# A change to a kernel

A Trainium2 kernel in raw Bass. Each change is traced through the code before it is run; then its result is given, and at the end why.

## The inputs

From the reference program:

~~~python
D_MODEL = 1024
BATCH = 1
SEQ = 256
DEPTH = 1
RET_HEADS = 8
RET_DK = 64
RET_DV = 128
DN_HEADS = 8
DN_DK = 128
DN_DV = 128
CHUNK = 128
SHORT_CONV = 4
FFN_CONV = 3
D_FF = 2816
ROPE_BASE = 10000.0
EPS = 1e-6
GN_EPS = 1e-5
RET_QK = RET_HEADS * RET_DK
RET_V = RET_HEADS * RET_DV
DN_QK = DN_HEADS * DN_DK
DN_V = DN_HEADS * DN_DV
SPLITS = (RET_QK, RET_QK, RET_V, RET_V, DN_QK, DN_QK, DN_V, DN_V, DN_HEADS, DN_HEADS, D_MODEL, D_MODEL)
D_IN = sum(SPLITS)
DN_CONV_CH = 2 * DN_QK + DN_V
DEPTH_2 = 2
N_META = 16
N_MIXERS = 2
EXPAND = 2
D_INNER = EXPAND * D_MODEL
RMS_EPS = 1e-6
N_RWKV_LAYERS = (DEPTH_2 + 1) // 2
N_MLA_LAYERS = DEPTH_2 // 2
RWKV_HEAD = 64
RWKV_HEADS = D_INNER // RWKV_HEAD
DECAY_LORA = 64
AAA_LORA = 64
RWKV_WIDTHS = (D_INNER, D_INNER, D_INNER, D_INNER, DECAY_LORA, AAA_LORA)
N_LERP = len(RWKV_WIDTHS)
RWKV_IN = sum(RWKV_WIDTHS)
GN_EPS_2 = 64e-5
MLA_HEADS = 16
QK_NOPE = 128
QK_ROPE = 64
V_HEAD = 128
Q_LORA = 512
KV_LORA = 256
Q_BLOCK = 128
def setup_inputs(seed=0):
    out = dict(first_inputs(seed))
    for name, value in second_inputs(seed + 1).items():
        if name != "x":
            out[name + "_2"] = value
    return out
def setup_inputs(seed=0):
    import zlib
    import numpy as np
    out = dict(_drawn_inputs(seed))
    spreads = {}
    factors = {'ffn_conv_b': 3.617,
     'rwkv_k_k_2': 3.21,
     'rwkv_ln_w_2': 2.977,
     'mla_q_norm_2': 5.043,
     'mla_kv_norm_2': 3.786,
     'rwkv_ln_b_2': 3.705}
    for name, (base, spread) in spreads.items():
        noise = np.random.default_rng([zlib.crc32(name.encode()), seed]).standard_normal(out[name].shape)
        drawn = base * np.exp(spread * noise) if base else spread * noise
        out[name] = __import__('jax').numpy.asarray(drawn.astype(out[name].dtype))
    for name, factor in factors.items():
        out[name] = (out[name] * factor).astype(out[name].dtype)
    return out
~~~

## The kernel

This version passes the check below. Parts that the changes do not touch are left out, as marked.

~~~python
from contextlib import ExitStack
import numpy as np
import concourse.bass as bass
from concourse import mybir
F32 = mybir.dt.float32
F32R = mybir.dt.float32r
ALU = mybir.AluOpType
ACT = mybir.ActivationFunctionType
AX_X = mybir.AxisListType.X
P = 128
D = 1024
DT = D // P
# ... lines 13 to 21 left out
PAIRS = RH // 2
RCH = [(0, META), (META, CH), (META + CH, CH)]
INNER = 2048
IT = INNER // P
# ... lines 26 to 41 left out
UB = 8
HALVES = 3
# ... lines 44 to 46 left out
GATES_WHOLE = 4
# ... lines 48 to 229 left out
def build(nc, xT, metaT, wstream, vecs, consts, decays, wdbda, wlora, gains, out):
    ctx = ExitStack()
    with ctx:
# ... lines 233 to 235 left out
        def S(name):
            if name not in sems:
                sems[name] = ctx.enter_context(nc.semaphore(name))
            return sems[name]
# ... lines 240 to 252 left out
        with ExitStack() as over_arena:
# ... lines 254 to 256 left out
            w_lo1 = part("w_lo1", [P, HALVES, UB * P])
            part("up_to_cols", [P, AT_COLS - AT_SCORES - HALVES * UB * P], F32)
            in_lo = part("in_lo", [P, DT, T1])
            w_hi1 = part("w_hi1", [P, HALVES, UB * P])
        with ExitStack() as over_arena:
            part("arena_start", [P, FFN_END], F32)
            w_hi2, w_lo2 = part("w_hi2", [P, HALVES, UB * P]), part("w_lo2", [P, HALVES, UB * P])
            u_hi, u_lo = part("u_hi", [P, DT, T1]), part("u_lo", [P, DT, T1])
            prod_hi, prod_lo = part("prod_hi", [P, FT, T1]), part("prod_lo", [P, FT, T1])
        with ExitStack() as over_arena:
            part("up_to_w_hi3", [P, W_HI_RW + HALVES * UB * P], F32)
# ... lines 268 to 275 left out
        with ExitStack() as over_arena:
# ... lines 277 to 279 left out
            w_hi_rw = part("w_hi_rw", [P, HALVES, UB * P])
            part("up_to_xg_lo", [P, XG_LO - W_HI_RW - HALVES * UB * P], F32)
# ... lines 282 to 297 left out
        raw = area(0, 24, T1 + 3)
# ... lines 299 to 316 left out
        decay_parts = [area(AT_SCORES + HALVES * UB * P, 3, T1), area(AT_COLS + DT * T1 + HALVES * UB * P, 2, T1),
# ... lines 318 to 354 left out
        yo = area(W_HI_RW + HALVES * UB * P, PAIRS, T2)
# ... lines 356 to 403 left out
        vt = area(taken[0], 3, INNER)
# ... lines 405 to 448 left out
        unit_start = list(range(4 * DT, 64, UB)) + list(range(128, 384, UB))
        first_units = len(unit_start)
        ffn_block = int(starts[92])
        ffn_units = ((2 * FT - UP_EARLY) * DT + DT * FT) // UB
        unit_start += [ffn_block + (UP_EARLY + i) * UB for i in range(ffn_units)]
        up_units = first_units + 2 * FT - UP_EARLY
        ffn_end = len(unit_start)
        rw_block = ffn_block + (UP_EARLY + ffn_units) * UB
        unit_start += [rw_block + i * UB for i in range(GATES_WHOLE, GATES_FIRST)]
        unit_start += [rw_block + (i + 1) * UB for i in range(GATES_FIRST, PAIRS + 3 * PAIRS)]
        rw_pairs, rw_end = ffn_end + PAIRS - GATES_WHOLE, len(unit_start)
        assert rw_block % CB == 0 and HALF_RING[0] * CB > rw_block and rw_end % 2 == 0
        head_block = NBLOCKS - 8 * IT - 4 * UB * (AH // 2)
        mla_block = head_block - (DT + 4 * DT + 4 * UB)
        unit_start += list(range(mla_block, NBLOCKS, UB))
        head_unit = rw_end + (head_block - mla_block) // UB
        out_unit = len(unit_start) - 8 * IT // UB
        assert head_block % CB == 0 and ffn_end % 2 == 0 and mla_block % UB == 0
        unit_at = {b: i for i, b in enumerate(unit_start)}
        def units_ahead(block):
            return min(rw_end + max(block - mla_block, 0) // UB + HALVES, len(unit_start))
        def down_units(b):
            return min(up_units + 3 + FT * (b + 1) // UB, ffn_end)
        def ends_output(i):
            end = unit_start[i] + UB
# ... lines 474 to 478 left out
        end_of_unit = [ends_output(i) for i in range(len(unit_start))]
# ... lines 480 to 483 left out
        def unit(i):
            at = ring_at(unit_start[i])
            whole = ring[:, at:at + UB * P]
            if i >= ffn_end:
                return whole, w_hi_rw[:, i % HALVES, :], ring_lo[:, at:at + UB * P], unit_start[i] // CB
            hi, lo = (w_hi1, w_lo1) if i < first_units else (w_hi2, w_lo2)
            return whole, hi[:, i % HALVES, :], lo[:, i % HALVES, :], unit_start[i] // CB
        def split_lo(engine, ops, i, signal):
            whole, hi, lo, c = unit(i)
            wait_loaded(engine, c)
            engine.wait_ge(S("w_hi_ready"), i + 1)
            ops.tensor_tensor(lo, whole, hi.bitcast(F32), ALU.subtract).then_inc(S(signal), 1)
        @block.sync
        def _(sp):
# ... lines 498 to 501 left out
            for c in range(NCHUNKS):
# ... lines 503 to 506 left out
                if last is not None and last * CB in unit_at and unit_at[last * CB] < ffn_end:
                    sp.wait_ge(S("w_lo_even"), unit_at[last * CB] // 2 + 1)
                    sp.wait_ge(S("w_lo_odd"), unit_at[last * CB] // 2 + 1)
# ... lines 510 to 524 left out
            for t in range(2):
                for half in range(2):
                    sp.wait_ge(S("h_tile"), 4 * DT + 2 * t + half + 1)
# ... lines 528 to 531 left out
        def _(pe):
            blk = [0]
            pn = [0]
# ... lines 535 to 544 left out
            def free_bank():
                if pn[0] >= 2:
                    pe.wait_ge(S("proj_taken"), pn[0] - 1)
                b = bank[pn[0] % 2]
                pn[0] += 1
# ... lines 550 to 557 left out
            def project_split(x_hi, x_lo, kt, signal=None, base=0, T=T1):
                b = free_bank()
                for k in range(kt):
                    j = (blk[0] - unit_start[0]) % UB
                    i = unit_at[blk[0] - j]
                    if j == 0:
                        pe.wait_ge(S(("w_lo_even", "w_lo_odd")[i % 2]), i // 2 + 1)
# ... lines 565 to 627 left out
            def ret_fill(slot):
                while ret_filled[0] < ret_fill_end(slot):
# ... lines 630 to 674 left out
            def dn_fill(upto):
                while dn_filled[0] < upto:
# ... lines 677 to 835 left out
            def fill(upto):
                while filled[0] < upto:
# ... lines 838 to 857 left out
                    else:
                        i, x = unit_at[blk[0] - k], {R_K: 0, R_R: 1, R_V: 2}[j]
                        if k == 0:
                            pe.wait_ge(S(("w_lo_even", "w_lo_odd")[i % 2]), i // 2 + 1)
# ... lines 862 to 871 left out
            def fill_out(n):
                for t, k, ends in out_blocks[outs_filled[0]:outs_filled[0] + n]:
                    if t < 2 and k == 0:
                        pe.wait_ge(S("proj_taken"), pn[0] - 1 + t)
# ... lines 876 to 952 left out
            pe.wait_ge(S("rw_zeroed"), 3)
            fill(RW_AHEAD)
            for p in range(PAIRS):
# ... lines 956 to 963 left out
                if p == PAIRS - 1:
                    assert pn[0] % 2 == 1
# ... lines 966 to 1040 left out
            pe.wait_ge(S("proj_taken"), pn[0] + 1)
# ... lines 1042 to 1050 left out
            pn[0] += 8
# ... lines 1052 to 1063 left out
            raw = pn[0]
            pe.wait_ge(S("lat_ready"), 1)
            norm(2, T2)
            for m in range(4):
                project_split(vg_hi[:, :, META:], vg_lo[:, :, META:], DT)
                if m == 0:
                    pe.wait_ge(S("proj_taken"), raw)
                    nc.tensor.matmul(bank[3][:, 0:T2], C("perm"), kr[:, 0, :], start=True, stop=True).then_inc(S("swapped"), 1)
            pe.wait_ge(S("mla_lo"), DT + 2)
            for g in range(4):
                i = unit_at[blk[0]]
                blk[0] += UB
                pe.wait_ge(S(("w_lo_even", "w_lo_odd")[i % 2]), i // 2 + 1)
                for a, n in RCH:
                    b = free_bank()
                    for k in range(2):
                        w_hi, w_lo = [x[:, 512 * k:512 * k + 512] for x in unit(i)[1:3]]
                        c_hi, c_lo = ckvn_hi[:, k, a:a + n], ckvn_lo[:, k, a:a + n]
                        nc.tensor.matmul(b[0:n, :], c_hi, w_hi, start=k == 0, stop=False)
                        nc.tensor.matmul(b[0:n, :], c_lo, w_hi, start=False, stop=False)
                        ins = nc.tensor.matmul(b[0:n, :], c_hi, w_lo, start=False, stop=k == 1)
                    ins.then_inc(S("proj_done"), 1)
                if g == 0:
                    pe.wait_ge(S("lat_ready"), 2)
                    norm(4, T1, 2)
            pe.wait_ge(S("kr_ready"), 1)
            for t in range(2):
                span = slice(META + t * P, META + (t + 1) * P)
                nc.tensor.transpose(bank[3][:, t * P:(t + 1) * P], sd[:, span], C("ident"))
                for k in range(DT):
                    ins = nc.tensor.transpose(bank[4 + 2 * t + k // 4][:, k % 4 * P:k % 4 * P + P], h[:, k, span], C("ident"))
# ... lines 1095 to 1105 stand in the diff
                    .then_inc(S("swapped"), 1)
            def project_k_q_k(pair):
                project_split(ckvn_hi, ckvn_lo, 2, T=T2)
                project_split(q_hi, q_lo, 4)
                project_split(ckvn_hi, ckvn_lo, 2, T=T2)
                in_ready[pair] = pn[0]
            def project_gate():
                project_split(vg_hi[:, :, META:], vg_lo[:, :, META:], DT)
            def scores(pair):
                pe.wait_ge(S("proj_taken"), in_ready[pair])
                pe.wait_ge(S("qr_ready"), pair + 1)
                if pair >= 1:
                    pe.wait_ge(S("at_masked"), 2 * pair)
                first, second = (0, 0, META + CH), (META + CH, P, T2)
                def plain(j, at, q0, nk, **kw):
                    return nc.tensor.matmul(bank[3 + j][:, at:at + nk], hin[:, j, 0, q0:q0 + P], hin[:, j, 1, 0:nk], **kw)
                def rotary(j, at, q0, nk, **kw):
                    r = slice(64 * j, 64 * j + 64)
                    return nc.tensor.matmul(bank[3 + j][:, at:at + nk], qr[r, pair % 2, 2, q0:q0 + P], kr[r, 1, 0:nk], **kw)
                for j in range(2):
                    plain(j, *first, start=True, stop=False)
                for j in range(2):
                    rotary(j, *first, start=False, stop=True)
                for j in range(2):
                    rotary(j, *second, start=True, stop=False)
                for j in range(2):
                    plain(j, *second, start=False, stop=True).then_inc(S("at_scores"), 1)
            def transpose_probs(hd):
                p = pr[:, hd % 2, :]
                pe.wait_ge(S("at_probs"), hd + 1)
# ... lines 1136 to 1141 left out
            def values(hd):
                pb = hd % 2
                pe.wait_ge(S("at_pT_taken"), hd + 1)
                if hd >= 1:
                    pe.wait_ge(S("at_o_taken"), hd)
                v = slice(hd * P, (hd + 1) * P)
                nc.tensor.matmul(bank[7][:, 0:T1], vt[:, 1, v], pT[:, pb, 0:T1], start=True, stop=False)
                nc.tensor.matmul(bank[7][:, P:T1], vt[:, 2, v], pT[:, pb, T1:3 * P], start=False, stop=False)
                nc.tensor.matmul(bank[7][:, 0:T1], vt[:, 0, v], pT[:, pb, 3 * P:], start=False, stop=True)\
                    .then_inc(S("at_o"), 1)
            def project_out(first, last):
                for n in range(first, last):
                    i = unit_at[blk[0]]
                    blk[0] += UB
                    half = n // 8
                    if n == 0:
                        pe.wait_ge(S("at_masked"), AH)
                    if n == 8:
                        pe.wait_ge(S("proj_taken"), pn[0])
                    pe.wait_ge(S(("w_lo_even", "w_lo_odd")[i % 2]), i // 2 + 1)
                    for j in range(2):
                        k = 2 * (n % 8) + j
                        if half == 0:
                            pe.wait_ge(S("mla_lo"), 2 + 4 + DT + k + 1)
                        w_hi, w_lo = [x[:, 512 * j:512 * j + 512] for x in unit(i)[1:3]]
                        for t in range(2):
                            tok = slice(t * P, (t + 1) * P)
                            b = last_bank[half][t]
                            nc.tensor.matmul(b[:, :], om_hi[:, k, tok], w_hi, start=k == 0, stop=False)
                            nc.tensor.matmul(b[:, :], om_lo[:, k, tok], w_hi, start=False, stop=False)
# ... lines 1172 to 1188 stand in the diff
                if more:
                    swap_q(pair + 1, raw)
                transpose_probs(b)
                if more:
                    project_k_q_k(pair + 1)
                else:
                    project_out(0, 1)
                values(b)
                if more:
                    project_gate()
            project_out(1, 16)
            assert blk[0] == NBLOCKS
        @block.scalar
        def _(act):
            taken_n = [0]
            parts_done = [0]
            chain = [0]
            def link(ins):
                chain[0] += 1
                ins.then_inc(S("act_chain"), 1)
                act.wait_ge(S("act_chain"), chain[0])
            def take(out, func=ACT.Copy, rows_=slice(0, P), n=T1, **kw):
                i = taken_n[0]
                taken_n[0] += 1
                act.wait_ge(S("proj_done"), i + 1 + parts_done[0])
                nc.scalar.activation(out, bank[i % 2][rows_, 0:n], func, **kw).then_inc(S("proj_taken"), 1)
            norm_n = [0]
            def norm_square(src, slot, T):
                nc.scalar.activation(sq[:, slot, 0:T], src, ACT.Square).then_inc(S("norm_sq"), 1)
            def norm_root(T, width):
# ... lines 1219 to 1222 left out
            def norm_of_h(base, T):
                for t in range(DT):
                    if base is not None:
                        act.wait_ge(S("h_tile"), base + t + 1)
# ... lines 1227 to 1229 left out
            def split_hi(upto):
                while split[0] < min(upto, len(unit_start)):
                    i = split[0]
                    split[0] += 1
                    whole, hi, _, c = unit(i)
                    wait_loaded(act, c)
                    if i >= HALVES:
                        act.wait_ge(*unit_used(i - HALVES))
                    nc.scalar.activation(hi, whole, ACT.Copy).then_inc(S("w_hi_ready"), 1)
            def root_table():
                nc.scalar.activation(eps_col(3), eps_col(0), ACT.Sqrt)
            def take_for_sum(outs, base):
                root_table()
                for b in range(DT + 1):
                    if b < DT:
                        if base:
                            split_hi(down_units(b))
                        take(outs[:, b, :])
                    if b >= 1:
                        act.wait_ge(S("h_tile"), base + b)
# ... lines 1250 to 1252 left out
                split_hi(first_units + 2)
# ... lines 1254 to 1264 left out
            nc.scalar.activation(sd[:, 0:1], raw[:, 0, 0:1], ACT.Sqrt)
# ... lines 1266 to 1276 left out
            split_hi(HALVES)
            act.wait_ge(S("vec_loaded"), 16)
            act.wait_ge(S("con_loaded"), 16)
            for b in range(2, 8):
                if b >= 4:
                    split_hi(b - 4 + HALVES)
                take(qkraw[:, b, :])
            for g in range(2):
                for t in range(2):
                    take(vtok[:, t, g * 512:(g + 1) * 512], n=512)
                if g == 0:
                    split_hi(4 + HALVES)
            def take_conv(b):
# ... lines 1290 to 1292 left out
                nc.scalar.activation(raw[:, b, 3:], bank[i % 2][:, 0:T1], ACT.Copy)
# ... lines 1294 to 1300 left out
            for b in range(24):
                split_hi(4 + b + HALVES)
# ... lines 1303 to 1305 left out
            for b in range(8):
                split_hi(min(28 + b + HALVES, first_units))
# ... lines 1308 to 1321 left out
            def ret_take(slot):
                while (ret_took[0] + 1) * DT <= ret_fill_end(slot):
# ... lines 1324 to 1368 left out
            def dn_take(upto):
                while (dn_took[0] + 1) * DT <= upto:
# ... lines 1371 to 1457 left out
            for m in range(2, FT):
                n = first_units + 2 * m - UP_EARLY
                split_hi(n + 3)
# ... lines 1461 to 1466 left out
                split_hi(n + 4)
# ... lines 1468 to 1471 left out
            split_hi(up_units + 3)
# ... lines 1473 to 1475 left out
            for b in range(DT):
                split_hi(down_units(b))
# ... lines 1478 to 1481 left out
                act.wait_ge(S("h_tile"), DT + b + 1)
# ... lines 1483 to 1496 left out
            split_hi(ffn_end + 1)
# ... lines 1498 to 1504 left out
            split_hi(ffn_end + HALVES)
# ... lines 1506 to 1512 left out
            for g in range(PAIRS):
# ... lines 1514 to 1522 left out
                if g < PAIRS - 1:
                    split_hi(ffn_end + max(HALVES, g))
# ... lines 1525 to 1557 left out
            def take_until(n):
                while took[0] < outs_at(n):
# ... lines 1560 to 1606 left out
            def split_rw(q, j):
                split_hi(min(rw_pairs + 3 * q + {R_K: 0, R_R: 1, R_V: 2}[j] + 1, rw_end))
            act.wait_ge(S("half_bias_ready"), 1)
            act.wait_ge(S("rw_zeroed"), 3)
# ... lines 1611 to 1655 left out
                        nc.scalar.activation(T0[:, 0:META], bank[3][:, 2 * P:2 * P + META], ACT.Copy)
                    nc.scalar.activation(Tr, bank[3][:, 0:2 * P].rearrange("p (a b) -> p a b", a=2), ACT.Copy)\
                        .then_inc(S("rw_t_taken"), 1)
                    keep_even(p, l)
                    if l + 1 < LEVELS:
                        pack(p, l + 1)
                    if p >= 1 and l % 2 == 1:
                        chain_z(p - 1, (l - 1) // 2)
                    take_until(fill_end(p, f"y{l}"))
                    if l == 2:
                        split_rw(p + 2, R_K)
                    if l == 3 and p + 1 < PAIRS:
                        exponentials(p + 1)
                    if l == 5:
                        split_rw(p + 2, R_R)
                    if p >= 1 and l % 2 == 1:
                        chain_sa(p - 1, (l - 1) // 2)
                    take_until(fill_end(p, f"delta{l}"))
                if p >= 1:
                    take_ys(p - 1)
            square(PAIRS - 2)
            deviation(PAIRS - 2)
            for c in range(3):
                chain_z(PAIRS - 1, c)
                chain_sa(PAIRS - 1, c)
            take_ys(PAIRS - 1)
            square(PAIRS - 1)
            deviation(PAIRS - 1)
            act.wait_ge(S("rw_pair_done"), PAIRS)
            parts_done[0] = OUT_PARTS
# ... lines 1686 to 1693 stand in the diff
                act.wait_ge(S("h_tile"), 3 * DT + t + 2)
                for i in (t, t + 1):
                    nc.scalar.activation(vg[:, i, :], h[:, i, :], ACT.Copy, scale=V("norm_pre_2", 8 + i)).then_inc(S("hg_ready"), 1)
                for i in (t, t + 1):
                    norm_square(h[:, i, :], i, T2)
# ... lines 1699 to 1704 stand in the diff
                act.wait_ge(S("lat_ready"), n)
                nc.scalar.activation(out, mean, ACT.Sqrt).then_inc(S("norm_sd"), 1)
            root_of(1, root_v, mean_v)
            split_ahead()
            take(kr[:, 0, :], n=T2)
            root_of(2, root_k, mean_k)
            for b in range(4):
                split_ahead()
                take_and_square(cq[:, b, :], 2 + b, T=T1)
                if b == 1:
                    for t in range(2):
                        act.wait_ge(S("cq_ready"), t + 1)
                        nc.scalar.activation(ckvn_hi[:, t, :], ckvn[:, t, :], ACT.Copy).then_inc(S("mla_hi"), 1)
            act.wait_ge(S("rw_zeroed"), 4)
            for g in range(4):
                for t, (_, n) in enumerate(RCH):
                    split_ahead()
                    take(vt[0:n, t, g * 512:(g + 1) * 512], rows_=slice(0, n), n=512)
                if g == 0:
                    root_of(3, root_q[:, 0:T1], mean_q[:, 0:T1])
                if g == 1:
# ... lines 1726 to 1734 stand in the diff
                for out, n in ((hin[:, 0, 1, :], T2), (hin[:, 1, 0, 0:T1], T1), (hin[:, 1, 1, :], T2)):
                    split_ahead()
                    take(out, n=n)
            def take_gate(hd):
                split_ahead()
                if hd >= 2:
                    act.wait_ge(S("at_o_taken"), hd - 1)
                i = taken_n[0]
                taken_n[0] += 1
                act.wait_ge(S("proj_done"), i + 1 + parts_done[0])
                nc.scalar.activation(hin[:, hd % 2, 2, 0:T1], bank[i % 2][:, 0:T1], ACT.Copy).then_inc(S("proj_taken"), 1)
            def tanh_gate(hd):
                act.wait_ge(S("at_scaled"), hd + 1)
                if hd >= 1:
                    act.wait_ge(S("at_gated"), hd)
                nc.scalar.activation(atanh, hin[:, hd % 2, 2, 0:T1], ACT.Tanh, scale=0.5).then_inc(S("at_tanh"), 1)
            def exponential(hd):
                pb = hd % 2
                act.wait_ge(S("at_max"), hd + 1)
                for i, cut in enumerate((slice(0, META + CH), slice(META + CH, SCORES))):
                    ins = nc.scalar.activation(pr[:, pb, cut], pr[:, pb, cut], ACT.Exp, scale=SCALE_A, bias=nm[:, pb, 2 + i:3 + i],
                                               accum_out=nm[:, pb, 4 + i:5 + i])
                ins.then_inc(S("at_exp"), 1)
            def take_pT(hd):
                pb = hd % 2
                act.wait_ge(S("at_pT"), hd + 1)
                nc.scalar.activation(pT[:, pb, 0:3 * P], bank[6][:, 0:3 * P], ACT.Copy)
                nc.scalar.activation(pT[:, pb, 3 * P:], bank[5][:, 0:T1], ACT.Copy).then_inc(S("at_pT_taken"), 1)
# ... lines 1763 to 1784 stand in the diff
                take_pT(b)
                if more:
                    round_out(a)
                    take_k_q_k(pair + 1)
                    take_gate(b)
            tanh_gate(AH - 1)
            round_out(AH - 1)
            split_hi(out_unit + 8 + 2)
            first_out = taken_n[0] + parts_done[0]
            for half in range(2):
                act.wait_ge(S("proj_done"), first_out + 4 * half + 4)
                for t in range(2):
                    if t:
                        act.wait_ge(S("proj_taken"), taken_n[0] + 2 * half + 1)
                    ins = nc.scalar.activation(sqf[:, 512 * t:512 * t + 512], last_bank[half][t][:, :], ACT.Square,
                                               accum_out=nm[:, half, t:t + 1])
                    ins.then_inc(S("norm_sq"), 1)
                if half == 0:
                    root_table()
                    split_hi(len(unit_start))
            act.wait_ge(S("norm_sq"), SQUARES + 4)
            act.wait_ge(S("at_max"), AH + 1)
            for t in range(2):
                ins = nc.scalar.activation(nm[:, 0, 4 + t:5 + t], nm[:, 1, t:t + 1], ACT.Sqrt, bias=nm[:, 0, 2 + t:3 + t], scale=1.0 / D)
            ins.then_inc(S("norm_sd"), 1)
        @block.vector
        def _(dve):
            chain = [0]
            V_ = nc.vector
            def link(ins):
# ... lines 1815 to 1828 left out
            V_.memset(raw[:, :, 0:3], 0.0).then_inc(S("raw_zeroed"), 1)
# ... lines 1830 to 1836 left out
            def split_even(upto):
                while 2 * evens[0] < min(upto, len(unit_start)):
                    split_lo(dve, V_, 2 * evens[0], "w_lo_even")
                    evens[0] += 1
            both = [first_units]
            def split_both(upto):
                while both[0] < upto:
                    split_lo(dve, V_, both[0], ("w_lo_even", "w_lo_odd")[both[0] % 2])
# ... lines 1845 to 1880 left out
            for s, first in enumerate(CONV_FROM):
# ... lines 1882 to 1884 left out
                for n, tap in enumerate((0, 1, 2)):
                    split_even(min(ahead + 2 * n + 2, first_units))
                    for b in range(8):
                        w = V("dn_conv_w", tap * 24 + first + b)
                        src, dst = raw[:, 8 * s + b, tap:tap + T1], conv[:, 8 * s + b, :]
# ... lines 1890 to 1962 left out
                link(V_.tensor_tensor(Ea, ATd, over(C("pair"), 4), ALU.mult))
# ... lines 1964 to 2006 left out
            def add_to_h(outs, first, base):
                for b in range(DT):
# ... lines 2009 to 2011 left out
                    V_.tensor_tensor(h[:, b, META:], h[:, b, META:], outs[:, b, :], ALU.add).then_inc(S("h_tile"), 1)
# ... lines 2013 to 2025 left out
                else:
                    dve.wait_ge(S("h_tile"), DT)
# ... lines 2028 to 2104 left out
            def final_norm(t):
                dve.wait_ge(S("norm_mix"), 3)
                V_.scalar_tensor_tensor(out=h[:, t, META:], in0=h[:, t, META:], scalar=V("g_final", t), in1=sd1,
                                        op0=ALU.mult, op1=ALU.mult).then_inc(S("h_tile"), 1)
# ... lines 2109 to 2169 left out
            def lower_rw(q, j):
                split_both(min(rw_pairs + 3 * q + {R_K: 0, R_R: 1, R_V: 2}[j] + 1, rw_end))
# ... lines 2172 to 2278 left out
                            V_.tensor_tensor(U0[p % 2][0:META, :, 8:], odd, delta, ALU.subtract)
                        else:
                            V_.tensor_tensor(after(U0p[(l + 1) % 2][0:META], l, 1), halves(odd, l), halves(delta, l), ALU.subtract)
                    odd, delta = Up[l % 2][:, 1], bank[4][:, 0:2 * P].rearrange("p (g n) -> p g n", g=4)
                    if l == LEVELS - 1:
                        ins = V_.tensor_tensor(Ur[p % 2][:, :, 64:], odd, delta, ALU.subtract)
                    else:
                        ins = V_.tensor_tensor(after(Up[(l + 1) % 2], l, 1), halves(odd, l), halves(delta, l), ALU.subtract)
                    ins.then_inc(S("rw_step"), 1)
                    if p >= 1 and l in (2, 4):
                        chain_state(p - 1, l // 2 - 1)
                    if ahead and l == 1:
                        feats_sums(p + 1)
                    elif ahead and l == 2:
                        feats_decay(p + 1)
                    elif ahead and l == 3:
                        feats_key(p + 1)
                        lower_rw(p + 2, R_K)
                    elif ahead and l == 4:
                        feats_bonus(p + 1)
                    elif ahead and l == 5:
                        feats_norm(p + 1, 1)
                    elif ahead:
                        feats_last(p + 1)
            evens[0] = rw_end // 2
            scale_norm(PAIRS - 2)
            finish(PAIRS - 2)
            for c in range(2):
                chain_state(PAIRS - 1, c)
            scale_norm(PAIRS - 1)
# ... lines 2309 to 2326 stand in the diff
                two = slice(t, t + 2)
                link(V_.tensor_tensor(h[:, two, :], h[:, two, :], over(sd[:, :], 2), ALU.mult))
                V_.tensor_tensor(h[:, two, :], h[:, two, :], mo[:, two, :], ALU.add).then_inc(S("h_tile"), 2)
# ... lines 2330 to 2335 stand in the diff
                dve.wait_ge(S("norm_sum"), sums[0])
                V_.scalar_tensor_tensor(out=out, in0=bank[2][:, 0:n], scalar=1.0 / width, in1=eps, op0=ALU.mult, op1=ALU.add)\
                  .then_inc(S("lat_ready"), 1)
# ... lines 2339 to 2363 stand in the diff
                V_.scalar_tensor_tensor(out=cqn[:, t, :], in0=cq[:, t, :], scalar=V("mla_q_norm_2", t), in1=fac_q[:, 0:T1],
# ... lines 2365 to 2371 stand in the diff
                link(V_.tensor_tensor(q[:, 1, :], q[:, 0, :], cosb[:, META:], ALU.mult))
                link(V_.tensor_tensor(q[:, 0, :], bank[2][:, 0:T1], sinb[:, META:], ALU.mult))
                V_.tensor_tensor(q[:, 2, :], q[:, 1, :], q[:, 0, :], ALU.add).then_inc(S("qr_ready"), 1)
            def gated(hd):
                g = hin[:, hd % 2, 2, 0:T1]
                dve.wait_ge(S("at_tanh"), hd + 1)
                V_.scalar_tensor_tensor(out=g, in0=atanh, scalar=1.0, in1=g, op0=ALU.add, op1=ALU.mult).then_inc(S("at_gated"), 1)
            def gate_scaled(hd):
                g = hin[:, hd % 2, 2, 0:T1]
                dve.wait_ge(S("proj_taken"), gate_taken[hd])
                V_.tensor_tensor(g, g, rs[:, META:], ALU.mult).then_inc(S("at_scaled"), 1)
            def output(hd):
                dve.wait_ge(S("at_o"), hd + 1)
                dve.wait_ge(S("at_gated"), hd + 1)
                V_.scalar_tensor_tensor(out=om[:, hd, :], in0=bank[7][:, 0:T1], scalar=0.5, in1=hin[:, hd % 2, 2, 0:T1],
                                        op0=ALU.mult, op1=ALU.mult).then_inc(S("at_o_taken"), 1)
            def mask(hd):
                p = pr[:, hd % 2, :]
                dve.wait_ge(S("at_scores"), hd + 1)
                if hd >= 2:
                    dve.wait_ge(S("at_pT"), hd - 1)
                V_.tensor_tensor(p, bank[3 + hd % 2][:, 0:SCORES], C("amask", SCORES), ALU.add).then_inc(S("at_masked"), 1)
            def maximum(hd):
                pb = hd % 2
                dve.wait_ge(S("at_masked"), hd + 1)
                V_.reduce_max(nm[:, pb, 0:1], pr[:, pb, 0:META + CH], axis=AX_X)
                link(V_.reduce_max(nm[:, pb, 1:2], pr[:, pb, META + CH:], axis=AX_X))
                V_.tensor_scalar(nm[:, pb, 2:4], nm[:, pb, 0:2], -SCALE_A, None, ALU.mult).then_inc(S("at_max"), 1)
            def scaled(hd):
                pb = hd % 2
                dve.wait_ge(S("at_exp"), hd + 1)
                link(V_.reciprocal(nm[:, pb, 6:8], nm[:, pb, 4:6]))
                for i, cut in enumerate((slice(0, META + CH), slice(META + CH, SCORES))):
                    ins = V_.tensor_scalar(pr[:, pb, cut], pr[:, pb, cut], nm[:, pb, 6 + i:7 + i], None, ALU.mult)
                ins.then_inc(S("at_probs"), 1)
            first_head = n1 + 7 + 12
            last = AH // 2 - 1
            gate_taken = [first_head + 5 + 7 * (hd // 2) + (1 if hd % 2 == 0 else 7 if hd // 2 < last else 2) for hd in range(AH)]
            def lower_out(hd):
                dve.wait_ge(S("mla_hi"), 2 + 4 + DT + hd + 1)
                V_.tensor_tensor(om_lo[:, hd, :], om[:, hd, :], om_hi[:, hd, :].bitcast(F32), ALU.subtract).then_inc(S("mla_lo"), 1)
            dve.wait_ge(S("swapped"), 3)
            for t in range(2):
                link(V_.reciprocal(nm[:, 0, t:t + 1], bank[3][:, t * P:t * P + 1]))
            for t in range(2):
# ... lines 2417 to 2451 stand in the diff
                c = slice(512 * half, 512 * half + 512)
                dve.wait_ge(S("proj_done"), first_out + 4 * half + 4)
                for t in (1, 0):
                    if t == 0:
                        dve.wait_ge(S("norm_sq"), SQUARES + 2 * half + 1)
                    V_.tensor_tensor(mo2[:, t, c], last_bank[half][t][:, :], gain_post[:, c], ALU.mult).then_inc(S("proj_taken"), 1)
# ... lines 2458 to 2464 stand in the diff
            dve.wait_ge(S("proj_taken"), gate_taken[AH - 1] + 4)
            for t in range(2):
                for half in range(2):
                    c = slice(512 * half, 512 * half + 512)
                    V_.scalar_tensor_tensor(out=h_tok[:, t, c], in0=mo2[:, t, c], scalar=nm[:, 0, 6 + t:7 + t], in1=h_tok[:, t, c],
                                            op0=ALU.mult, op1=ALU.add).then_inc(S("h_tile"), 1)
        @block.gpsimd
        def _(pool):
            for i in range(1, first_units, 2):
                split_lo(pool, nc.gpsimd, i, "w_lo_odd")
            pool.wait_ge(S("ret_decayed"), 8)
            nc.gpsimd.memset(U0w, 0.0).then_inc(S("rw_zeroed"), 1)
            pool.wait_ge(S("rw_zeroed"), 1)
            nc.gpsimd.memset(A20p, 0.0).then_inc(S("rw_zeroed"), 1)
            pool.wait_ge(S("rw_zeroed"), 2)
            nc.gpsimd.memset(T0, 0.0).then_inc(S("rw_zeroed"), 1)
            pool.wait_ge(S("rw_zeroed"), 3)
            pool.wait_ge(S("proj_done"), 92 + 2 * FT + DT)
            nc.gpsimd.memset(lo[64:128, 0, :], 0.0).then_inc(S("lo_zeroed"), 1)
# ... lines 2484 to 2496 stand in the diff
    n += [2 * DT - 1, 1] + [DT] * (PAIRS - 1)
    for p in range(PAIRS):
        n += [DT if RW_OUTS[j] > 1 else 0 for j in rw_order(p)]
    n += [len(m) * (k1 - k0) for m, k0, k1 in OUT_PIECES] + [2 * DT - 1, 1] + [DT] * 5 + [0, 0, 8] * 4
    n += [4, 4, 2, 4, 2]
    for pair in range(AH // 2):
        n += [DT] + [4, 4, 2, 4, 2] * (pair + 1 < AH // 2) + [DT]
    return n + [IT] * 8
def kernel(**inputs):
    import concourse.bacc as _bacc
    from concourse.bass_utils import run_bass_kernel_spmd as _run
    a = {k: np.asarray(v) for k, v in inputs.items()}
    two = {k: (v[0] if v.ndim == 3 else v) for k, v in a.items()}
    stream = np.zeros((NCHUNKS, P, CB, P), np.float32)
    for b, (w, r0, pieces) in enumerate(weight_order()):
        at = 0
        for c0, n in pieces:
            stream[b // CB, :, b % CB, at:at + n] = two[w][r0:r0 + P, c0:c0 + n]
            at += n
    vecs = np.zeros((P, NVEC), np.float32)
    for name, n in VECTORS:
        if name == "a_log":
            vecs[:H1, VOFF[name]] = a["dn_a_log"].reshape(-1)
        elif name == "dt_bias":
            vecs[:H1, VOFF[name]] = a["dn_dt_bias"].reshape(-1)
        else:
            vecs[:, VOFF[name]:VOFF[name] + n] = a[name].reshape(n, P).T
    consts = np.concatenate([v.astype(np.float32) for v in CONST.values()], axis=1)
    arrays = {
# ... lines 2526 to 2543 left out
~~~

## The check

Each version is built for the chip and then run in the instruction-level simulator with its race detector on. The run must end, and the outputs must be finite and agree with the reference within bounds. A version can fail by a data race, a semaphore race, a deadlock, NaN or inf, wrong values, a read of memory that it has not written, or a refusal by the build. The simulator fills memory that was never written with NaN and refuses most reads of bytes that still belong to an earlier tile. The race detector takes semaphore waits and drains, with what follows from them, as order. Queue order serves between TensorE's matmuls and transposes, except in the row-tile case below; on another engine it does not order a compute instruction's write after an earlier compute instruction's read, whatever the distance. It also counts as data races, when nothing orders them, two engines on one PSUM bank and 32-partition quadrant, reads included; two matmuls from different row tiles of one tiling mode into one bank and quadrant; and two Pool instructions in which different Q7 cores both read or both write the same 16 partitions, the cores being counted from each operand's start partition. A wait on an engine's compute instruction covers its earlier compute instructions. Most reads of SBUF or PSUM bytes last written under another tensor's name are refused, padding included.

## Change 1, to the kernel above

~~~diff
--- before.py
+++ after.py
@@ -1095,11 +1095,11 @@
             ins.then_inc(S("swapped"), 1)
             in_ready = {}
             q_hi, q_lo = cqn_hi, cqn_lo
-            def project_rope_q(pair):
+            def project_rope():
                 project_split(q_hi, q_lo, 4)
-                raw = pn[0]
+                return pn[0]
+            def project_q():
                 project_split(q_hi, q_lo, 4)
-                return raw
             def swap_q(pair, raw):
                 pe.wait_ge(S("proj_taken"), raw)
                 nc.tensor.matmul(bank[2][:, 0:T1], C("perm"), qr[:, pair % 2, 0, :], start=True, stop=True)\
@@ -1172,17 +1172,20 @@
                             ins = nc.tensor.matmul(b[:, :], om_hi[:, k, tok], w_lo, start=False, stop=k == IT - 1)
                     ins.then_inc(S("unit_used" if end_of_unit[i] is None else "proj_done"), 1)
             pe.wait_ge(S("mla_lo"), DT + 2 + 4)
-            raw = project_rope_q(0)
+            raw = project_rope()
+            project_q()
+            swap_q(0, raw)
             project_k_q_k(0)
-            swap_q(0, raw)
             for pair in range(AH // 2):
                 a, b = 2 * pair, 2 * pair + 1
                 more = pair + 1 < AH // 2
                 scores(pair)
                 project_gate()
+                if more:
+                    raw = project_rope()
                 transpose_probs(a)
                 if more:
-                    raw = project_rope_q(pair + 1)
+                    project_q()
                 else:
                     project_gate()
                 values(a)
@@ -1686,8 +1689,6 @@
             def split_ahead():
                 split_hi(units_ahead(int(starts[taken_n[0] + 1 + parts_done[0]])))
             for b, t in enumerate(OUT_ENDS + [5, 6, 7]):
-                if b == 6:
-                    split_hi(rw_end + HALVES)
                 take_and_square(mo[:, t, :], b, out_bank(t), scale=V("norm_post_2", t))
             norm_root(T2, D)
             for t in range(0, DT, 2):
@@ -1699,6 +1700,7 @@
             for t in range(DT):
                 act.wait_ge(S("hg_ready"), 2 * DT + t + 1)
                 nc.scalar.activation(vg_hi[:, t, :], vg[:, t, :], ACT.Copy).then_inc(S("mla_hi"), 1)
+            split_hi(rw_end + 2)
             for b in range(2):
                 take_and_square(ckv[:, b, :], b)
             def root_of(n, out, mean):
@@ -1726,9 +1728,10 @@
                     for t in range(4):
                         act.wait_ge(S("cq_ready"), 2 + t + 1)
                         nc.scalar.activation(cqn_hi[:, t, :], cqn[:, t, :], ACT.Copy).then_inc(S("mla_hi"), 1)
-            def take_rope_q(pair):
+            def take_rope(pair):
                 split_ahead()
                 take(qr[:, pair % 2, 0, :])
+            def take_q():
                 split_ahead()
                 take(hin[:, 0, 0, 0:T1])
             def take_k_q_k(pair):
@@ -1763,22 +1766,25 @@
             def round_out(hd):
                 act.wait_ge(S("at_o_taken"), hd + 1)
                 nc.scalar.activation(om_hi[:, hd, :], om[:, hd, :], ACT.Copy).then_inc(S("mla_hi"), 1)
-            take_rope_q(0)
+            take_rope(0)
+            take_q()
             take_k_q_k(0)
             for pair in range(AH // 2):
                 a, b = 2 * pair, 2 * pair + 1
                 more = pair + 1 < AH // 2
                 exponential(a)
+                exponential(b)
                 if pair:
                     tanh_gate(a - 1)
-                exponential(b)
                 take_gate(a)
+                if more:
+                    take_rope(pair + 1)
+                take_pT(a)
+                tanh_gate(a)
                 if pair:
                     round_out(a - 1)
-                take_pT(a)
-                tanh_gate(a)
                 if more:
-                    take_rope_q(pair + 1)
+                    take_q()
                 else:
                     take_gate(b)
                     round_out(a)
@@ -2309,18 +2315,17 @@
             finish(PAIRS - 1)
             n1 = p0 + len(RW_OUTS) * PAIRS
             n1 += 8
-            odds = [rw_end // 2]
-            def split_odd(upto):
-                while 2 * odds[0] + 1 < min(upto, len(unit_start)):
-                    split_lo(dve, V_, 2 * odds[0] + 1, "w_lo_odd")
-                    odds[0] += 1
+            low = [rw_end]
+            def split_all(upto):
+                while low[0] < min(upto, len(unit_start)):
+                    split_lo(dve, V_, low[0], ("w_lo_even", "w_lo_odd")[low[0] % 2])
+                    low[0] += 1
             def next_root():
                 norm_n[0] += 1
                 dve.wait_ge(S("norm_sd"), norm_n[0])
             def lower_rows(lo_, full, hi, n):
                 dve.wait_ge(S("mla_hi"), n)
                 V_.tensor_tensor(lo_, full, hi.bitcast(F32), ALU.subtract).then_inc(S("mla_lo"), 1)
-            split_odd(rw_end + 2)
             next_root()
             dve.wait_ge(S("proj_taken"), n1)
             for t in range(0, DT, 2):
@@ -2330,6 +2335,7 @@
             link(V_.scalar_tensor_tensor(out=eps_sd, in0=sd[:, :], scalar=EPS, in1=sd[:, :], op0=ALU.mult, op1=ALU.mult))
             for t in range(DT):
                 lower_rows(vg_lo[:, t, :], vg[:, t, :], vg_hi[:, t, :], t + 1)
+            split_all(rw_end + 1)
             sums = [4]
             def mean_of(out, n, eps, width):
                 sums[0] += 1
@@ -2339,25 +2345,29 @@
             mean_of(mean_v, T2, eps_sd, D)
             dve.wait_ge(S("lat_ready"), 1)
             link(V_.tensor_scalar(eps_v, mean_v, EPS, None, ALU.mult))
+            split_all(rw_end + 2)
             next_root()
             link(V_.reciprocal(rs[:, :], root_v))
+            split_all(rw_end + 3)
             mean_of(mean_k, T2, eps_v, 256)
+            split_all(rw_end + 4)
             next_root()
             link(V_.reciprocal(fac_k, root_k))
             for t in range(2):
                 V_.scalar_tensor_tensor(out=ckvn[:, t, :], in0=ckv[:, t, :], scalar=V("mla_kv_norm_2", t), in1=fac_k,
                                         op0=ALU.mult, op1=ALU.mult).then_inc(S("cq_ready"), 1)
-            split_odd(rw_end + 4)
             cosb, sinb = C("cos", T2), C("sin", T2)
             dve.wait_ge(S("swapped"), 2)
             link(V_.tensor_tensor(kr[:, 1, :], kr[:, 0, :], cosb, ALU.mult))
             link(V_.tensor_tensor(kr[:, 0, :], bank[3][:, 0:T2], sinb, ALU.mult))
             link(V_.tensor_tensor(kr[:, 1, :], kr[:, 1, :], kr[:, 0, :], ALU.add))
             V_.tensor_tensor(kr[:, 1, :], kr[:, 1, :], rs[:, :], ALU.mult).then_inc(S("kr_ready"), 1)
+            split_all(rw_end + 5)
             for t in range(2):
                 lower_rows(ckvn_lo[:, t, :], ckvn[:, t, :], ckvn_hi[:, t, :], DT + t + 1)
-            split_odd(rw_end + 8)
+            split_all(rw_end + 8)
             mean_of(mean_q[:, 0:T1], T1, eps_v[:, META:], 512)
+            split_all(rw_end + 9)
             next_root()
             link(V_.reciprocal(fac_q[:, 0:T1], root_q[:, 0:T1]))
             for t in range(4):
@@ -2365,7 +2375,7 @@
                                         op0=ALU.mult, op1=ALU.mult).then_inc(S("cq_ready"), 1)
             for t in range(4):
                 lower_rows(cqn_lo[:, t, :], cqn[:, t, :], cqn_hi[:, t, :], DT + 2 + t + 1)
-            split_odd(head_unit + HALVES)
+            split_all(head_unit + 2)
             def rotate_q(pair):
                 q = qr[:, pair % 2]
                 dve.wait_ge(S("swapped"), 3 + pair + 1)
@@ -2417,35 +2427,38 @@
                 for half in range(2):
                     V_.tensor_scalar(h_tok[:, t, 512 * half:512 * half + 512], bank[4 + 2 * t + half][:, :], nm[:, 0, t:t + 1], None, ALU.mult)
             rotate_q(0)
+            split_all(head_unit + 4)
             for pair in range(AH // 2):
                 a, b = 2 * pair, 2 * pair + 1
                 mask(a)
                 maximum(a)
-                if pair >= 1:
-                    gate_scaled(a - 1)
                 mask(b)
                 maximum(b)
                 scaled(a)
                 if pair >= 1:
+                    gate_scaled(a - 1)
+                scaled(b)
+                if pair >= 1:
                     gated(a - 1)
                     output(a - 1)
-                scaled(b)
                 gate_scaled(a)
-                split_odd(head_unit + 4 * pair + 5)
+                split_all(head_unit + 4 * pair + 5)
                 gated(a)
                 if pair >= 1:
                     lower_out(a - 1)
+                split_all(head_unit + 4 * pair + 6)
                 output(a)
                 if pair < last:
                     rotate_q(pair + 1)
-                split_odd(head_unit + 4 * pair + 7)
+                split_all(head_unit + 4 * pair + 7)
                 lower_out(a)
+                split_all(min(head_unit + 4 * pair + 8, out_unit + HALVES))
             gate_scaled(AH - 1)
             gated(AH - 1)
             output(AH - 1)
-            split_odd(out_unit + 3)
+            split_all(out_unit + 3)
             lower_out(AH - 1)
-            split_odd(out_unit + 8 + 2)
+            split_all(out_unit + 8 + 2)
             dve.wait_ge(S("vec_loaded"), 32)
             first_out = gate_taken[AH - 1] + OUT_PARTS
             for half in range(2):
@@ -2458,7 +2471,7 @@
                 if half == 0:
                     dve.wait_ge(S("norm_sq"), SQUARES + 2)
                     V_.tensor_scalar(nm[:, 0, 2:4], nm[:, 0, 0:2], 1.0 / D, EPS, ALU.mult, ALU.add).then_inc(S("at_max"), 1)
-                    split_odd(len(unit_start))
+                    split_all(len(unit_start))
             norm_n[0] += 1
             dve.wait_ge(S("norm_sd"), norm_n[0])
             link(V_.reciprocal(nm[:, 0, 6:8], nm[:, 0, 4:6]))
@@ -2484,13 +2497,8 @@
             pool.wait_ge(S("lo_zeroed"), 1)
             nc.gpsimd.memset(lo[0:64, 1, :], 0.0).then_inc(S("lo_zeroed"), 1)
             pool.wait_ge(S("lo_zeroed"), 2)
-            pool.wait_ge(S("w_lo_even"), rw_end // 2)
-            for i in range(rw_end, len(unit_start), 2):
-                split_lo(pool, nc.gpsimd, i, "w_lo_even")
-                if i == rw_end + 2:
-                    pool.wait_ge(S("h_tile"), 4 * DT)
-                    nc.gpsimd.memset(vt[:, 0, :], 0.0).then_inc(S("rw_zeroed"), 1)
-                    pool.wait_ge(S("rw_zeroed"), 4)
+            pool.wait_ge(S("h_tile"), 4 * DT)
+            nc.gpsimd.memset(vt[:, 0, :], 0.0).then_inc(S("rw_zeroed"), 1)
 DN_SCALE = 128 ** -0.5
 def gemm_sizes():
     n = [DT] * 8 + [0, 4 * DT] * 2 + [DT] * 56 + [DT] * 8 + [14, 2] + [DT] * 14 + [DT] * (2 * FT) + [FT] * 8
~~~

### Trace

1. The hunks in order.
 - PE helper: `project_rope_q` becomes `project_rope` and `project_q` (banks 0/1).
 - PE order: `swap_q(0)` (bank 2) moves before `project_k_q_k(0)`; `project_rope()` for the next pair moves before `transpose_probs(a)`.
 - ACT: `split_hi(rw_end + HALVES)` goes from b == 6; `split_hi(rw_end + 2)` comes after `vg_hi` (`w_hi_rw`, `w_hi_ready`).
 - ACT: `take_rope`/`take_q` are separated; `exponential(b)`, `take_rope`, `take_pT(a)`, `tanh_gate(a)`, `round_out(a-1)` are reordered.
 - DVE: `split_odd` becomes `split_all`, doing both parities at new points (`ring_lo`, `w_lo_even`, `w_lo_odd`); `gate_scaled(a-1)` and `scaled(b)` move.
 - Pool: its even splits and their waits go; the `vt` memset waits only on `h_tile`.

2. Are the low-half counts still right? PE waits for `i // 2 + 1` on the parity of i. `low = [rw_end]` starts where `split_both(... rw_end)` ended, and `rw_end % 2 == 0` is asserted. Units run in order on DVE, so each parity rises by one per unit, as before. One engine makes both counts here, so no two engines' increments mix. `ring_lo` reuse sits behind `wait_loaded`; the sync lines for these units are left out, but their text is unchanged. PE's use of a unit follows its low half.

3. Does Pool's memset lose an order? The removed `w_lo_even` wait and the split at `rw_end + 2` (`w_hi_ready`) came before it. `h_tile >= 4 * DT` remains. DVE reaches it after `next_root()`, hence after all out-projection takes and after its own splits below `rw_end`. Both removed waits are implied. ACT keeps `wait_ge(S("rw_zeroed"), 4)` before writing `vt`; the removed self-wait had nothing behind it but further splits.

4. Can the early splits lock? Let r = `rw_end`. The span from `mla_block` is 72 blocks: unit r is kr, r+1..r+4 cq, r+5..r+8 vt, and `head_unit` = r+9. ACT may make high unit i once unit i-3 is used.
 - `split_hi(r+2)` makes r and r+1 before the ckv takes. DVE `split_all(r+1)` follows `vg_lo`, so it can finish; mean_v then gives `lat_ready` 1.
 - `split_all(r+2)` needs r+1, present. `split_all(r+3)` and `(r+4)` need r+2 and r+3. ACT makes them in `split_ahead()` before the kr take (end 8 blocks, limit r+4), needing unit r used; its low half is done. ACT's next wait, `lat_ready` 2, comes after that split, and DVE gives it between the two.
 - `split_all(r+5)` needs r+4, hence unit r+1 used: cq 0, whose low half exists.
 - `split_all(r+8)` needs r+7, hence r+4 used; its low half came in `(r+5)`.
 - `split_all(r+9)` needs r+8, made before the third vt take of g = 0, with unit r+5 used. mean_q's `lat_ready` 3 precedes it on DVE, and ACT makes r+8 before `root_of(3)`. Open at each step.
 - `split_all(head_unit+2)` needs r+10, with r+7 used by g = 2. Its low half is done.

5. Does `swap_q(0, raw)` block PE? It needs the rope take. ACT's limit at that take is r+12, needing r+8 used by g = 3. The take then runs, and bank 2 is free, since `mla_lo` >= DT+2+4 follows DVE's mean_q read. `swapped` reaches 4, which `rotate_q(0)` wants. `split_all(head_unit+4)` needs h+3 (h = `head_unit`), made before `take_q` once unit h is used. PE's k_q_k uses h+1, already low.

6. Pair 0 by hand. PE: scores, gate 0 on h+2, rope on h+3, both low through h+3. ACT: exp 0, exp 1, gate (limit h+6, needs h+2 used), rope, `take_pT(0)`, tanh. DVE: masks, maxima, `scaled(0)`, `scaled(1)`, `gate_scaled(0)`, `split_all(h+5)` and `(h+6)`, both high already. `output(0)` needs `values(0)`, behind `project_q` on h+3; its bank is gate 0's, taken. Then `rotate_q(1)`; `split_all(h+7)` needs h+3 used, met before `take_q`. `lower_out(0)` needs `round_out(0)` after `take_pT(1)`. `split_all(h+8)` needs h+4 used: k_q_k of pair 1, whose low half came in `(h+5)`. PE's gate 1 uses h+5, low by `(h+6)`. No cycle.

7. A middle pair, pair 1. Gate 2 uses h+6 and rope h+7, both low. `tanh_gate(1)` needs `gate_scaled(1)`, which now follows `scaled(2)`; that needs exp 2, and exp 2 and 3 both precede the tanh on ACT. `output(1)` uses `at_o` 2, set in pair 0. `tanh_gate(2)` waits for `at_gated` 2, set by `gated(1)` before `gate_scaled(2)`, so `atanh` is not overwritten early. `lower_out(1)` follows `gated(2)` and needs `round_out(1)`, which ACT issues after `tanh_gate(2)`. Met. `split_all(h+9)` and `(h+10)` need limits that gate 1 and gate 2 set.

8. The last pair. `out_unit` = h+32. `split_all(h+33)` comes from gate 13's limit, `(h+34)` from gate 14's, `(h+35)` from gate 15's with h+31 used, low since pair 6's `(h+32)`. `project_out(0, 1)` uses h+32, low, and needs `mla_lo` for heads 0 and 1 only. `values(15)` needs `at_o_taken` 15 from `output(14)`, which waits for nothing later. `split_all(out_unit+10)` needs unit out+6 used, and its low halves arrive one by one. `split_all(len)` follows `norm_sq` SQUARES+2, given before ACT's own last split.

9. Is an operand overwritten early? `take_rope(pair+1)` writes `qr[:, (pair+1)%2, 0]`. Its last users are `rotate_q(pair-1)` and the swap matmul before it; ACT has waited for `at_max` of this pair, which DVE issues after that rotation, and `swapped` covered the matmul. `take_q` writes `hin[:, 0, 0]`, read by `scores(pair)`: `at_scores`, the mask and `at_max` order it. `pT` and banks 5/6 keep their sequence; the printed waits of `take_pT` and `values` are unchanged, though part of `transpose_probs` is left out. `swap_q` rewrites bank 2 after `at_probs` of this pair, past `rotate_q(pair)`'s read.

10. Do the take counts match? Five initial takes remain; each pair but the last takes gate, rope, q, k, q, k, gate. `gate_taken` offsets 1, 7 and final 2 hold, and PE projects in that order, so banks alternate equally.

11. Forecast: the riskiest access is ACT's earlier write of `qr` slot 0 in `take_rope(pair+1)`, closed by `act.wait_ge(S("at_max"), hd + 1)`. The riskiest wait is `split_all(h+4p+8)`, closed by k_q_k running before `values(b)`. No fault was found; the residue is in unprinted lines. A pass is expected.

Verdict before the run: it passes the check (chance of passing: 87 in 100).

### Result

The version passed the check. It also gave the right result on a Trainium2 chip.

## Why change 1 passed

A near version deadlocked:

~~~text
DeadlockException: Deadlock detected!
simulate(): machine quiescent with 8 timeline(s) still parked — deadlock:
  Core 0: DVE waits for ACT, ACT waits for DVE.
  Core 0: DVE is stuck at I-17660 (TensorTensor, kernel.py:495): w_hi_ready (Sem220) is 202 and must be >= 203. ACT I-13980 (Activation, kernel.py:1241) would add 1, but comes 4 instructions after I-13974, where ACT is stuck; 12 more instructions would add to it.
  Core 0: ACT is stuck at I-13974 (EventSemaphore, just before kernel.py:1753): at_scaled (Sem251) is 15 and must be >= 16. DVE I-17662 (TensorTensor, kernel.py:2392) would add 1, but comes 1 instruction after I-17660, where DVE is stuck.
[cut]
~~~

From that version to this one:

~~~diff
--- before.py
+++ after.py
@@ -2453,5 +2453,5 @@
                 split_all(head_unit + 4 * pair + 7)
                 lower_out(a)
-                split_all(head_unit + 4 * pair + 8)
+                split_all(min(head_unit + 4 * pair + 8, out_unit + HALVES))
             gate_scaled(AH - 1)
             gated(AH - 1)
~~~

The easiest place to break is the end of DVE's last pair, and this line holds it: `split_all(min(head_unit + 4 * pair + 8, out_unit + HALVES))`. The head has 32 units, so `out_unit` is `head_unit + 32`. Uncapped, pair 7 asks for `head_unit + 36`, whose last unit is `out_unit + 3`.

ACT's last high halves before `tanh_gate(AH - 1)` come from gate 15's `split_ahead()`. That take ends at `out_unit`, so `units_ahead` stops at `out_unit + HALVES`, after unit `out_unit + 2`. The next ones come from `split_hi(out_unit + 8 + 2)`, behind `act.wait_ge(S("at_scaled"), hd + 1)`. Its increment is DVE's `gate_scaled(AH - 1)`, issued just after the split. With the cap, the pair's earlier `split_all(head_unit + 4 * pair + 7)` has already reached that limit, so the last call does nothing.

The near version shows the cycle. DVE I-17660 needs `w_hi_ready` 203 and has 202; I-13980 would add it, behind I-13974. ACT waits there for `at_scaled` 16, which I-17662 would give. So 202 is the index of unit `out_unit + 3`. The rule is in the code (a high half precedes its low half, and queued waits block later work), and the message confirms it.

The trace in hindsight. Step 8 decided it: its last-pair limits stop at `h+35`, gate 15's limit, though it never names the cap.
- Step 11 is false in "closed by k_q_k running before `values(b)`": pair 7 has no k_q_k, and the `min` closes it.
- Step 3 is false in "Both removed waits are implied": the split at `rw_end + 2` waited for `w_hi_ready` `rw_end + 3`. The printed lines give that only at kr's `split_ahead()`, after `h_tile` 4 * DT.
- Step 4 is false in "ACT's next wait, `lat_ready` 2": kr's `take` waits on `proj_done` first.

Steps 2 and 9 leaned on left-out sync and `transpose_probs` lines, and step 3's `vt` layout is unprinted. The pass settles those doubts for the simulator; the chip run gave right results.

To carry over. When low-half splits move onto the engine that also gates the high-half maker, compare every split's upper bound with what the maker issues before its next wait on that engine, and do the last loop trip separately, where the look-ahead runs past the last take.
